# A change to a kernel

A Trainium2 kernel in raw Bass. Each change is traced through the code before it is run; then its result is given, and at the end why.

## The inputs

From the reference program:

~~~python
D_MODEL = 1024
BATCH = 1
SEQ = 2048
DEPTH = 1
CHUNK = 64
CONV_WIDTH = 3
D_CONV = D_MODEL
HEAD_DIM = 64
N_HEADS = D_MODEL // HEAD_DIM
D_RWKV = N_HEADS * HEAD_DIM
DECAY_RANK = 64
AAA_RANK = 64
VMIX_RANK = 32
GATE_RANK = 128
N_EXPERTS = 32
N_GROUPS = 8
EXPERTS_PER_GROUP = N_EXPERTS // N_GROUPS
TOP_K = 2
D_EXPERT = 512
M_BLK = 128
NORM_EPS = 1e-6
LN_X_EPS = 64e-5
N_PLAIN = 3 * D_CONV + 2 * D_MODEL
N_SHIFT = 3 * D_RWKV + DECAY_RANK + AAA_RANK + GATE_RANK
N_IN = N_PLAIN + N_SHIFT
kernel_name = 'hybrid_conv_rwkv7_grouped_moe_trunk'
_drawn_inputs = setup_inputs
def setup_inputs(seed: int = 0) -> dict:
    key = jax.random.key(seed)
    ks = jax.random.split(key, 32)
    f32 = jnp.float32
    nrm = lambda k, shape, scale: jax.random.normal(k, shape, f32) * scale
    inv = lambda n: float(n) ** -0.5
    return {
        'x': nrm(ks[0], (BATCH, SEQ, D_MODEL), 1.0),
        'c': nrm(ks[1], (BATCH, D_MODEL), 1.0),
        'w_ada': nrm(ks[2], (DEPTH, D_MODEL, 6 * D_MODEL), 0.5 * inv(D_MODEL)),
        'b_ada': nrm(ks[3], (DEPTH, 6 * D_MODEL), 0.01),
        'norm1_gain': 1.0 + nrm(ks[4], (DEPTH, D_MODEL), 0.05),
        'norm2_gain': 1.0 + nrm(ks[5], (DEPTH, D_MODEL), 0.05),
        'w_in': nrm(ks[6], (DEPTH, D_MODEL, N_IN), inv(D_MODEL)),
        'token_mu': jax.random.uniform(ks[7], (DEPTH, N_SHIFT), f32),
        'conv_w': nrm(ks[8], (DEPTH, CONV_WIDTH, D_CONV), inv(CONV_WIDTH)),
        'w0': jnp.linspace(-6.0, -1.0, D_RWKV, dtype=f32)[None, :] + nrm(ks[9], (DEPTH, D_RWKV), 0.1),
        'decay_up': nrm(ks[10], (DEPTH, DECAY_RANK, D_RWKV), 0.1 * inv(DECAY_RANK)),
        'a0': nrm(ks[11], (DEPTH, D_RWKV), 0.1),
        'aaa_up': nrm(ks[12], (DEPTH, AAA_RANK, D_RWKV), 0.5 * inv(AAA_RANK)),
        'gate_up': nrm(ks[13], (DEPTH, GATE_RANK, D_RWKV), inv(GATE_RANK)),
        'k_k': 0.85 + nrm(ks[14], (DEPTH, D_RWKV), 0.05),
        'k_a': 1.0 + nrm(ks[15], (DEPTH, D_RWKV), 0.05),
        'r_k': nrm(ks[16], (DEPTH, N_HEADS, HEAD_DIM), 0.1),
        'ln_x_w': 1.0 + nrm(ks[17], (DEPTH, D_RWKV), 0.05),
        'ln_x_b': nrm(ks[18], (DEPTH, D_RWKV), 0.01),
        'vmix_down': nrm(ks[19], (DEPTH - 1, D_MODEL, VMIX_RANK), inv(D_MODEL)),
        'vmix_up': nrm(ks[20], (DEPTH - 1, VMIX_RANK, D_RWKV), inv(VMIX_RANK)),
        'v0': nrm(ks[21], (DEPTH - 1, D_RWKV), 0.1),
        'w_out': nrm(ks[22], (DEPTH, D_MODEL, D_MODEL), inv(D_MODEL)),
        'w_router': nrm(ks[23], (D_MODEL, N_EXPERTS), inv(D_MODEL)),
        'router_bias': nrm(ks[24], (N_EXPERTS,), 0.01),
        'w_expert_in': nrm(ks[25], (DEPTH, N_EXPERTS, D_MODEL, 2 * D_EXPERT), inv(D_MODEL)),
        'w_expert_out': nrm(ks[26], (DEPTH, N_EXPERTS, D_EXPERT, D_MODEL), inv(D_EXPERT)),
        'final_gain': 1.0 + nrm(ks[27], (D_MODEL,), 0.05),
    }
def setup_inputs(seed=0):
    import zlib
    import numpy as np
    out = dict(_drawn_inputs(seed))
    spreads = {}
    factors = {'decay_up': 8.0,
     'a0': 4.535,
     'k_k': 4.097,
     'k_a': 3.375,
     'ln_x_w': 3.959,
     'ln_x_b': 34.188}
    for name, (base, spread) in spreads.items():
        noise = np.random.default_rng([zlib.crc32(name.encode()), seed]).standard_normal(out[name].shape)
        drawn = base * np.exp(spread * noise) if base else spread * noise
        out[name] = __import__('jax').numpy.asarray(drawn.astype(out[name].dtype))
    for name, factor in factors.items():
        out[name] = (out[name] * factor).astype(out[name].dtype)
    return out
~~~

## The kernel

This version passes the check below. Parts that the changes do not touch are left out, as marked.

~~~python
import math
from contextlib import ExitStack
import concourse.bass as bass
from concourse import mybir
F32 = mybir.dt.float32
I32 = mybir.dt.int32
U32 = mybir.dt.uint32
ALU = mybir.AluOpType
ACT = mybir.ActivationFunctionType
AX = mybir.AxisListType
ds = bass.ds
P = 128
D = 1024
KT = D // P
T = 2048
G = 512
NG = T // G
C = 64
NC = G // C
STEPS = KT * NG
NTILE = T // P
HD = 64
NE = 32
NGRP = 8
EPG = NE // NGRP
DE = 512
NB = 64
# ... lines 28 to 55 left out
NUSE = len(PLAN)
ON_ACT = [u for u in PLAN if u[0] == "TR"]
ON_DVE = [u for u in PLAN if u[0] != "TR"]
def build(nc, io, out):
    ctx = ExitStack()
    with ctx:
        names = """consts_ready c_sig cond_ready par_rows par_T par_ready ada_done ada_row ada_T mod_ready xn_ready rw_in
        parq_step rank_done rank_carry rank_scaled rank_mixed rank_out rank_saved cleared ups_in gate_in wa_in gd_in
        par_step zdec_done zaaa_done sgT_done cum_done norm_done center_done var_done gup_done bonus_done
        proj_done sg_ready a_ready carry_saved sgT_copied ksq_ready norm_max rk_ready rkbd_ready kk_ready
# ... lines 66 to 72 stand in the diff
        ada_trip""".split()
        S = {n: ctx.enter_context(nc.semaphore(n)) for n in names}
        by_slot = "ada_w x_in mT_in x5_in x1_out xn2_out we_in xg_in y_out y8_in x8_in o_out".split()
        SL = {n: [ctx.enter_context(nc.semaphore(f"{n}{s}")) for s in range(2)] for n in by_slot}
        w_in_sem = [ctx.enter_context(nc.semaphore(f"w_{n}_in")) for n, _ in COLS]
        def sb(stack, name, shape, dt=F32):
            return stack.enter_context(nc.sbuf_tensor(name, shape, dt))
        def dram(name, shape, dt=F32):
            return nc.dram_tensor(name, shape, dt, kind="Internal").ap()
        rank_s = dram("rank_s", [2, P, T])
        merged_s = dram("merged_s", [D, T])
# ... lines 84 to 90 stand in the diff
        M0, M1 = banks[2], banks[3]
        SA, SB, SC, SD = banks[4], banks[5], banks[6], banks[7]
        RING = [SD, SA, SB, SC]
        ident = sb(ctx, "ident", [P, P])
        ones_bd = sb(ctx, "ones_bd", [P, P])
        center = sb(ctx, "center", [P, P])
        tri = sb(ctx, "tri", [P, P])
        mN = sb(ctx, "mN", [P, 192])
        m0n = sb(ctx, "m0n", [P, P])
        m0Tn = sb(ctx, "m0Tn", [P, P])
        mlev = sb(ctx, "mlev", [P, 5, P])
        PT = sb(ctx, "PT", [P, NQ, KT])
        PT2 = sb(ctx, "PT2", [P, 18])
        om2 = sb(ctx, "om2", [P, 2])
        adaT = sb(ctx, "adaT", [P, 48])
        modc = sb(ctx, "modc", [P, 4, KT])
        epsc = sb(ctx, "epsc", [P, 4])
        nz = sb(ctx, "nz", [P, NG])
        main = ctx.enter_context(ExitStack())
        p1 = ExitStack()
# ... lines 111 to 113 left out
        csig = sb(p1, "csig", [P, KT])
        cond = sb(p1, "cond", [P, KT])
        adaw = sb(p1, "adaw", [P, 2, KT, 512])
        adarow = sb(p1, "adarow", [1, 48 * P])
        ada48 = sb(p1, "ada48", [48, P])
        iop = sb(p1, "iop", [P, P], I32)
        iof = sb(p1, "iof", [P, P], I32)
# ... lines 121 to 127 left out
        p1.close()
        hT = sb(main, "hT", [P, KT, T])
        p2 = ExitStack()
# ... lines 131 to 133 left out
        p3 = ExitStack()
        wrank = sb(p3, "wrank", [P, KT, 256])
# ... lines 136 to 138 left out
        p3.close()
        p2.close()
        p4 = ExitStack()
        w = sb(p4, "w", [P, 8, KT, P])
# ... lines 143 to 179 left out
        St = sb(p4, "St", [P, 2, P])
        pcs = sb(p4, "pcs", [P, NC])
        p4.close()
        main.close()
        rk = sg
        yc, rs = yT, sq
        sgT = Pinv
        rn = cg
        g1b = sb(ctx, "g1b", [P, D])
        g2b = sb(ctx, "g2b", [P, D])
# ... lines 190 to 195 stand in the diff
        x5 = sb(p5, "x5", [P, 2, D])
        x1t = sb(p5, "x1t", [P, 2, D])
        xn2 = sb(p5, "xn2", [P, 2, D])
        sq5 = sb(p5, "sq5", [P, D])
        st5 = sb(p5, "st5", [P, 2, 4])
        h2T = sb(p5, "h2T", [P, 2, KT, P])
        wr = sb(p5, "wr", [P, KT, NE])
# ... lines 203 to 231 stand in the diff
        xg = sb(p7, "xg", [P, 2, D])
        idxs = sb(p7, "idxs", [P, 2], U32)
        xT = sb(p7, "xT", [P, 2, KT, P])
        gsig = sb(p7, "gsig", [P, 2, DE])
        actb = sb(p7, "actb", [P, 2, DE])
        aT = sb(p7, "aT", [P, 2, DE])
        ysb = sb(p7, "ysb", [P, 2, D])
        p7.close()
        p8 = ExitStack()
        ya = sb(p8, "ya", [P, 2, D])
        yb = sb(p8, "yb", [P, 2, D])
        x8 = sb(p8, "x8", [P, 2, D])
        c8 = sb(p8, "c8", [P, 2, D])
        o8 = sb(p8, "o8", [P, 2, D])
        sq8 = sb(p8, "sq8", [P, D])
        st8 = sb(p8, "st8", [P, 2, 4])
        dix = sb(p8, "dix", [P, 2, 2], U32)
        wdx = sb(p8, "wdx", [P, 2, 2])
        p8.close()
        block = ctx.enter_context(nc.Block())
# ... lines 252 to 261 left out
        e_in = io["w_expert_in"]
        e_out = io["w_expert_out"]
# ... lines 264 to 289 left out
        def _(sp):
# ... lines 291 to 302 left out
            for n in range(12):
                if n >= 2:
                    sp.wait_ge(S["ada_done"], n - 1)
                sp.dma_start(adaw[:, n % 2], w_ada[:, :, 512 * n:512 * n + 512]).then_inc(SL["ada_w"][n % 2], 16)
# ... lines 307 to 313 left out
            def load_x(n, s):
                if not last_pair_free(n):
                    sp.wait_ge(S["tr_done"], (n - 2) * 2 + 2)
                sp.dma_start(xt[:, s], x_rows[ds(n * P, P), :]).then_inc(SL["x_in"][s], 16)
# ... lines 318 to 327 left out
            def load_col(j, ct):
                sp.dma_start(w[:, j], w_cols[:, :, ds(ct * P + COLS[j][1], P)]).then_inc(w_in_sem[j], 16)
            def load_ups(ct):
                sp.dma_start(UP[0:64, 0, :], io["decay_up"][0, :, ds(ct * P, P)]).then_inc(S["ups_in"], 16)
                sp.dma_start(UP[64:128, 1, :], io["aaa_up"][0, :, ds(ct * P, P)]).then_inc(S["ups_in"], 16)
            def load_gate(ct):
                sp.dma_start(UP[:, 2, :], io["gate_up"][0, :, ds(ct * P, P)]).then_inc(S["gate_in"], 16)
# ... lines 335 to 341 left out
            def load_step(ct, g, final=False):
# ... lines 343 to 354 left out
                if not first(i):
                    sp.wait_ge(S["merged_ready"], i)
                    pct, pg = (ct, g - 1) if g else (ct - 1, NG - 1)
                    sp.dma_start(merged_s[ds(pct * P, P), pg * G:pg * G + G], mg[:, :]).then_inc(S["merged_out"], 16)
# ... lines 359 to 369 left out
            with sp.Fori(1, KT - 1) as ct:
                for g in range(NG):
                    load_step(ct, g)
            for g in range(NG):
                load_step(KT - 1, g, final=g == NG - 1)
            sp.wait_ge(S["merged_ready"], STEPS)
            sp.dma_start(merged_s[(KT - 1) * P:, (NG - 1) * G:], mg[:, :]).then_inc(S["merged_out"], 16)
            sp.wait_ge(S["merged_out"], 16 * STEPS)
# ... lines 378 to 383 left out
            sp.dma_start(brow5[0:1, 3 * D:3 * D + NE], io["router_bias"].rearrange("(o n) -> o n", o=1))\
                .then_inc(S["bcast_rows"], 16)
            mview = merged_s.rearrange("(k p) t -> p k t", p=P)
            def load5(n, s):
# ... lines 388 to 390 left out
                sp.dma_start(mT[:, s], mview[:, :, ds(n * P, P)]).then_inc(SL["mT_in"][s], 16)
                sp.dma_start(x5[:, s], x_rows[ds(n * P, P), :]).then_inc(SL["x5_in"][s], 16)
            def store5(n, s):
                sp.wait_ge(S["x1_ready"], n + 1)
                sp.dma_start(x1_s[ds(n * P, P), :], x1t[:, s]).then_inc(SL["x1_out"][s], 16)
                sp.wait_ge(S["xn2_ready"], n + 1)
                sp.dma_start(xn2_s[ds(n * P, P), :], xn2[:, s]).then_inc(SL["xn2_out"][s], 16)
            load5(0, 0)
            load5(1, 1)
            with sp.Fori(1, NTILE // 2) as h:
                for s in range(2):
                    store5(h * 2 + s - 2, s)
# ... lines 403 to 413 stand in the diff
                    sp.wait_ge(S["y2_done"], n - 1)
                e = sp.value_load(blk[0:1, ds(n, 1)], min_val=0, max_val=NE - 1)
                sp.dma_start(WI[:, s], e_in[0, ds(e, 1), :, :].rearrange("e (k p) n -> p (e k) n", p=P))\
                    .then_inc(SL["we_in"][s], 16)
                sp.dma_start(WO[:, s], e_out[0, ds(e, 1), :, :].rearrange("e (k p) n -> p (e k) n", p=P))\
                    .then_inc(SL["we_in"][s], 16)
            def store_y(n, s):
                sp.wait_ge(S["y_act"], n + 1)
                sp.wait_ge(S["y_dve"], n + 1)
                sp.dma_start(y_s[ds(n * P, P), :], ysb[:, s]).then_inc(SL["y_out"][s], 16)
            load_expert(0, 0)
            load_expert(1, 1)
            with sp.Fori(1, NB // 2) as h:
                for s in range(2):
                    load_expert(h * 2 + s, s)
                    store_y(h * 2 + s - 2, s)
            for s in range(2):
                store_y(NB - 2 + s, s)
            def load8(n, s):
                if not (isinstance(n, int) and n < 2):
                    sp.wait_ge(S["x2_ready"], n - 1)
                sp.dma_start(x8[:, s], x1_s[ds(n * P, P), :]).then_inc(SL["x8_in"][s], 16)
            def store8(n, s):
                sp.wait_ge(S["o_ready"], n + 1)
                sp.dma_start(out_rows[ds(n * P, P), :], o8[:, s]).then_inc(SL["o_out"][s], 16)
            for s in range(2):
                sp.wait_ge(SL["y_out"][s], 16 * NB // 2)
# ... lines 441 to 448 left out
            for s in range(2):
                sp.wait_ge(SL["o_out"][s], 16 * NTILE // 2)
        @block.gpsimd
        def _(pool):
            nc.gpsimd.memset(ident[:, :], 0.0).then_inc(S["patterns"], 1)
            nc.gpsimd.memset(low[:, :], 1.0).then_inc(S["patterns"], 1)
            nc.gpsimd.memset(upp[:, :], 1.0).then_inc(S["patterns"], 1)
            nc.gpsimd.iota(iop[:, :], pattern=[[0, P]], base=0, channel_multiplier=1).then_inc(S["patterns"], 1)
            nc.gpsimd.iota(iof[:, :], pattern=[[1, P]], base=0, channel_multiplier=0).then_inc(S["patterns"], 1)
            pool.wait_ge(S["patterns"], 5)
            nc.gpsimd.affine_select(out=ident[:, :], in_=ident[:, :], compare_op=ALU.not_equal, fill=1.0, base=0,
                                    pattern=[[-1, P]], channel_multiplier=1).then_inc(S["patterns"], 1)
            nc.gpsimd.affine_select(out=low[:, :], in_=low[:, :], compare_op=ALU.is_gt, fill=0.0, base=0,
# ... lines 462 to 476 stand in the diff
                           allow_small_or_imprecise_dtypes=True).then_inc(S["patterns"], 1)
            nc.gpsimd.memset(sut[:, :], 1.0).then_inc(S["patterns"], 1)
            nc.gpsimd.memset(onesq[:, :], 1.0).then_inc(S["patterns"], 1)
            pool.wait_ge(S["patterns"], 15)
# ... lines 481 to 491 stand in the diff
            for s in range(2):
                pool.wait_ge(SL["xn2_out"][s], 16 * NTILE // 2)
            def gather(n, s):
                if not (isinstance(n, int) and n < 2):
                    pool.wait_ge(SL["xg_in"][s], (n // 2) * 16)
                    pool.wait_ge(S["tr_done"], 4 * NTILE + (n - 1) * 2)
                nc.gpsimd.tensor_copy(idxs[:, s:s + 1], IDX[:, ds(n, 1)]).then_inc(S["index_col"], 1)
                pool.wait_ge(S["index_col"], n + 1)
                nc.gpsimd.tensor_tensor(gate[:, 0:1], gate[:, 1:2], gate[:, 1:2], ALU.add)
                pool.indirect_dma_start(out=xg[:, s], out_offset=None, in_=xn2_s,
                                        in_offset=bass.IndirectOffsetOnAxis(idxs[:, s:s + 1], 0))\
                    .then_inc(SL["xg_in"][s], 16)
            gather(0, 0)
            gather(1, 1)
            with pool.Fori(1, NB // 2) as h:
                for s in range(2):
                    gather(h * 2 + s, s)
            for s in range(2):
                pool.wait_ge(SL["y_out"][s], 16 * NB // 2)
            def gather8(n, s):
                if not (isinstance(n, int) and n < 2):
                    pool.wait_ge(S["y12"], n - 1)
                    pool.wait_ge(S["index_col"], NB + n - 1)
                nc.gpsimd.tensor_copy(dix[:, s, :], dest[:, :, ds(n, 1)].rearrange("p a b -> p (a b)"))\
                    .then_inc(S["index_col"], 1)
                pool.wait_ge(S["index_col"], NB + n + 1)
                nc.gpsimd.tensor_tensor(gate[:, 0:1], gate[:, 1:2], gate[:, 1:2], ALU.add)
                pool.indirect_dma_start(out=ya[:, s], out_offset=None, in_=y_s,
                                        in_offset=bass.IndirectOffsetOnAxis(dix[:, s, 0:1], 0))\
                    .then_inc(SL["y8_in"][s], 16)
                pool.indirect_dma_start(out=yb[:, s], out_offset=None, in_=y_s,
                                        in_offset=bass.IndirectOffsetOnAxis(dix[:, s, 1:2], 0))\
                    .then_inc(SL["y8_in"][s], 16)
# ... lines 525 to 530 left out
        def _(pe):
            mm, tr = nc.tensor.matmul, nc.tensor.transpose
            pe.wait_ge(S["patterns"], 6)
            pe.wait_ge(S["par_rows"], 16 * 18)
            tr(PJ[0][:, 0:112], rows1[:, :], ident[0:112, 0:112])
            tr(PJ[1][:, 0:18], rows2[:, :], ident[0:18, 0:18]).then_inc(S["par_T"], 1)
            pe.wait_ge(S["cond_ready"], 1)
            for n in range(12):
                pe.wait_ge(SL["ada_w"][n % 2], 16 * (n // 2 + 1))
# ... lines 540 to 542 left out
                for k in range(KT):
                    ins = mm(bk[0:1, :], cond[:, k:k + 1], adaw[:, n % 2, k, :], start=k == 0, stop=k == KT - 1)
                ins.then_inc(S["ada_done"], 1)
            pe.wait_ge(S["ada_trip"], 32)
            tr(SA[:, 0:48], ada48[:, :], ident[0:48, 0:48]).then_inc(S["ada_T"], 1)
            def transpose_x(n, s):
# ... lines 549 to 551 left out
                for k in range(4):
                    ins = tr(PJ[0][:, k * P:k * P + P], xt[:, s, k * P:k * P + P], ident[:, :])
# ... lines 554 to 556 left out
                for k in range(4, 8):
                    ins = tr(PJ[1][:, (k - 4) * P:(k - 3) * P], xt[:, s, k * P:k * P + P], ident[:, :])
# ... lines 559 to 563 left out
            for g in range(NG):
                for m in range(2):
                    if g:
                        pe.wait_ge(S["rank_mixed"], 2 * (g - 1) + m + 1)
                    for k in range(KT):
                        ins = mm((M0, M1)[m][:, :], wrank[:, k, m * P:m * P + P], hT[:, k, g * G:g * G + G],
                                 start=k == 0, stop=k == KT - 1)
# ... lines 571 to 573 left out
            def zdec(i):
# ... lines 575 to 578 left out
                mm(M0[:, :], UP[:, 0, :], WAc[:, :], start=True, stop=True).then_inc(S["zdec_done"], 1)
            def zaaa(i):
                if not first(i):
                    pe.wait_ge(S["branch"], i * 3 - 1)
                mm(M1[:, :], UP[:, 1, :], WAc[:, :], start=True, stop=True).then_inc(S["zaaa_done"], 1)
            def sg_transposes(i):
                pe.wait_ge(S["sg_ready"], i + 1)
                for j in range(4):
                    ins = tr(M0[:, j * P:j * P + P], sg[:, j * P:j * P + P], ident[:, :])
                ins.then_inc(S["sgT_done"], 1)
            def cum(i):
                pe.wait_ge(S["sgT_copied"], i + 1)
                pe.wait_ge(S["a_ready"], i + 1)
                for j in range(4):
                    ins = mm(M1[:, j * P:j * P + P], sgT[:, j * P:j * P + P], tri[:, :], start=True, stop=True)
                ins.then_inc(S["cum_done"], 1)
            def norm(i):
                pe.wait_ge(S["ksq_ready"], i + 1)
                mm(M0[:, :], ones_bd[:, :], sq[:, :], start=True, stop=True).then_inc(S["norm_done"], 1)
            def gup(i):
# ... lines 599 to 604 left out
                mm(M1[:, :], UP[:, 2, :], GDc[:, :], start=True, stop=True).then_inc(S["gup_done"], 1)
            def bonus(i):
# ... lines 607 to 612 left out
                mm(M0[:, :], rkbd[:, :], rk[:, :], start=True, stop=True).then_inc(S["bonus_done"], 1)
            def centred(q):
                pe.wait_ge(S["yT_copied"], q + 1)
                mm(M1[:, :], center[:, :], yT[:, :], start=True, stop=True).then_inc(S["center_done"], 1)
            def variance(q):
                pe.wait_ge(S["yc_step"], q * 2 + 2)
                mm(M0[:, :], ones_bd[:, :], sq[:, :], start=True, stop=True).then_inc(S["var_done"], 1)
# ... lines 620 to 624 left out
            def proj(i, j, between):
# ... lines 626 to 630 left out
                for k in range(KT):
                    ins = mm(PJ[j % 2][:, :], w[:, j, k, :], hT[:, k, ds(group(i) * G, G)],
                             start=k == 0, stop=k == KT - 1)
                    if k == KT - 1:
# ... lines 635 to 637 left out
            def seq_x(q, c):
# ... lines 639 to 646 left out
                mm(SA[:, 0:P], GKb[:, c, 64:192], tok[:, 0, c, :], start=True, stop=False)
                mm(SA[:, 0:P], AR[:, c, 64:192], St[:, c % 2, :], start=False, stop=True).then_inc(S["x_done"], 1)
            def seq_u(q, c):
                pe.wait_ge(S["x_copied"], q * NC + c + 1)
                mm(SA[:, 0:P], Qm[:, c, :], xs[:, :], start=True, stop=True).then_inc(S["u_done"], 1)
            def seq_sy(q, c):
# ... lines 653 to 655 left out
                mm(SB[:, 0:P], tok[:, 2, c, :], tok[:, 0, c, :], start=True, stop=False)
                mm(SB[:, 0:P], tok[:, 1, c, :], ut[:, :], start=False, stop=True).then_inc(S["s_done"], 1)
                n = 128 if c < NC - 1 else 64
                y = SC[:, c * C:c * C + n]
                mm(y, tok[:, 0, c, :], GKb[:, c, 0:n], start=True, stop=False)
                mm(y, ut[:, :], LTb[:, c, 0:n], start=False, stop=False)
                mm(y, St[:, c % 2, :], AR[:, c, 0:n], start=False, stop=True).then_inc(S["y_done"], 1)
# ... lines 663 to 675 left out
            def grams(i):
                pe.wait_ge(S["operands"], i * 5 + 4)
                for n, u in enumerate(PLAN):
# ... lines 679 to 690 left out
                    if kind == "L":
                        for c in range(4 * b, 4 * b + 4):
                            ins = mm(bk[:, (c % 4) * P:(c % 4) * P + P], AR[:, c, 64:192], Bb[:, c, :],
                                     start=True, stop=True)
                    elif kind in ("LT", "GK"):
                        if u == ("GK", 0, 0, 0):
                            pe.wait_ge(S["operands"], i * 5 + 5)
                        for z in range(2):
                            c = 4 * b + 2 * h + z
                            ins = mm(bk[:, z * 192:z * 192 + 192], (Bb if kind == "LT" else Kb)[:, c, :],
                                     AR[:, c, :], start=True, stop=True)
                    elif kind == "TR":
                        if b == 0:
                            pe.wait_ge((S["V_written"], S["hats"], S["hats"])[lv], (i + 1, i * 2 + 1, i * 2 + 2)[lv])
                        for c in range(4 * b, 4 * b + 4):
                            ins = tr(bk[:, (c % 4) * P:(c % 4) * P + P], (Vb, Bb, Kb)[lv][:, c, :], ident[:, :])
                    else:
# ... lines 708 to 712 left out
                        for c in range(4 * b, 4 * b + 4):
                            ins = mm(bk[:, (c % 4) * P:(c % 4) * P + P],
# ... lines 715 to 740 left out
            with pe.Fori(1, STEPS) as i:
                step(i, i - 1)
            for c in range(NC):
                seq_x(STEPS - 1, c)
                seq_u(STEPS - 1, c)
                seq_sy(STEPS - 1, c)
            pe.wait_ge(S["branch"], STEPS * 3 - 1)
            centred(STEPS - 1)
            pe.wait_ge(S["branch"], STEPS * 3)
            variance(STEPS - 1)
            pe.wait_ge(S["bcast_rows"], 64)
            pe.wait_ge(S["cleared"], 9)
            pe.wait_ge(S["yc_step"], STEPS * 2)
            pe.wait_ge(S["rs_step"], STEPS * 2 - 1)
            for n in range(7):
                wd = 512 if n < 6 else NE
                if n >= 2:
                    pe.wait_ge(S["bcast_ready"], n - 1)
                mm(PJ[n % 2][:, 0:wd], ones_row[0:1, :], brow5[0:1, 512 * n:512 * n + wd], start=True, stop=True)\
# ... lines 760 to 762 left out
            def out_product(n, s):
                pe.wait_ge(SL["mT_in"][s], uses(n) * 16)
                if not (isinstance(n, int) and n < 2):
                    pe.wait_ge(S["mixed"], n - 1)
                for j in range(2):
                    for k in range(KT):
                        ins = mm(banks[2 * s + j][:, :], mT[:, s, k, :], wo[:, k, j * 512:j * 512 + 512],
                                 start=k == 0, stop=k == KT - 1)
                ins.then_inc(S["mix_done"], 1)
            def router(n, s):
                pe.wait_ge(S["xn2_ready"], n + 1)
                for half in range(2):
                    if not first(n):
                        pe.wait_ge((S["T_act"], S["T_dve"])[half], NTILE + n)
                    for k in range(4):
                        kk_ = 4 * half + k
                        ins = tr((SA, SB)[half][:, k * P:k * P + P], xn2[:, s, kk_ * P:kk_ * P + P], ident[:, :])
# ... lines 780 to 782 left out
                if not first(n):
                    pe.wait_ge(S["logit_copied"], n)
                for k in range(KT):
                    ins = mm(SC[:, 0:NE], h2T[:, s, k, :], wr[:, k, :], start=k == 0, stop=k == KT - 1)
                ins.then_inc(S["logit_done"], 1)
            out_product(0, 0)
            out_product(1, 1)
            router(0, 0)
            with pe.Fori(1, NTILE // 2) as h:
                out_product(h * 2, 0)
                router(h * 2 - 1, 1)
                out_product(h * 2 + 1, 1)
                router(h * 2, 0)
            router(NTILE - 1, 1)
            pe.wait_ge(S["rank_mm"], 1)
# ... lines 798 to 805 stand in the diff
                pe.wait_ge(SL["xg_in"][s], uses(n) * 16)
                for half in range(2):
                    if not first(n):
                        pe.wait_ge((S["T_act"], S["T_dve"])[half], 2 * NTILE + n)
                    for k in range(4):
                        kk_ = 4 * half + k
                        ins = tr(TX[half][:, k * P:k * P + P], xg[:, s, kk_ * P:kk_ * P + P], ident[:, :])
                    ins.then_inc(S["tr_done"], 1)
            def gate_up(n, s):
                pe.wait_ge(SL["we_in"][s], uses(n) * 32)
# ... lines 816 to 819 left out
                for j in range(2):
                    for k in range(KT):
                        ins = mm(GU[j][:, :], xT[:, s, k, :], WI[:, s, k, j * DE:j * DE + DE],
                                 start=k == 0, stop=k == KT - 1)
                ins.then_inc(S["gu_done"], 1)
            def act_T(n, s):
# ... lines 826 to 828 left out
                for k in range(4):
                    ins = tr(TA[:, k * P:k * P + P], actb[:, s, k * P:k * P + P], ident[:, :])
                ins.then_inc(S["actT_done"], 1)
            def down(n, s):
# ... lines 833 to 836 left out
                for j in range(2):
                    for k in range(DE // P):
                        ins = mm(Y2[j][:, :], aT[:, s, k * P:k * P + P], WO[:, s, k, j * 512:j * 512 + 512],
                                 start=k == 0, stop=k == DE // P - 1)
# ... lines 841 to 847 left out
            with pe.Fori(1, NB // 2) as h:
# ... lines 849 to 854 left out
            act_T(NB - 1, 1)
            down(NB - 1, 1)
        @block.scalar
        def _(act):
# ... lines 859 to 862 left out
            def norm_x(n, s):
                act.wait_ge(SL["x_in"][s], uses(n) * 16)
# ... lines 865 to 871 left out
            def evac_x(n):
                act.wait_ge(S["tr_done"], n * 2 + 1)
                for k in range(4):
                    ins = fn(hT[:, k, ds(n * P, P)], PJ[0][:, k * P:k * P + P], ACT.Identity,
# ... lines 876 to 925 left out
            def step(i, q):
# ... lines 927 to 935 left out
                fn(T3[:, :, 0:1], T3[:, :, G:G + 1], ACT.Copy, scale=nz[:, ds(group(i), 1)]).then_inc(S["carry_saved"], 1)
# ... lines 937 to 1004 left out
            with act.Fori(1, STEPS) as i:
                step(i, i - 1)
            for c in range(NC):
                seq(STEPS - 1, c)
            copy_y(STEPS - 1)
            act.wait_ge(S["post_step"], STEPS * 4 - 7)
            centre(STEPS - 1)
            rstd(STEPS - 1)
# ... lines 1013 to 1021 left out
            def evac5(n, s):
# ... lines 1023 to 1028 left out
                fn(aff[:, ds(n * NE, NE)], SC[:, 0:NE], ACT.Copy).then_inc(S["logit_copied"], 1)
# ... lines 1030 to 1037 left out
            act.wait_ge(S["logit_copied"], NTILE)
            fn(aff[:, :], aff[:, :], ACT.Sigmoid).then_inc(S["aff_ready"], 1)
# ... lines 1040 to 1050 left out
            def y_half(n, s):
                act.wait_ge(S["y2_done"], n + 1)
                if not (isinstance(n, int) and n < 2):
                    act.wait_ge(SL["y_out"][s], (n // 2) * 16)
# ... lines 1055 to 1060 left out
            act.wait_ge(S["idx_ready"], 1)
# ... lines 1062 to 1067 left out
            with act.Fori(1, NB // 2) as h:
# ... lines 1069 to 1074 left out
            actT(NB - 1, 1)
            y_half(NB - 1, 1)
            def tile8(n, s):
                act.wait_ge(SL["y8_in"][s], uses(n) * 32)
# ... lines 1079 to 1081 left out
                fn(c8[:, s], ya[:, s], ACT.Copy, scale=wts[:, 0, ds(n, 1)]).then_inc(S["y1w"], 1)
# ... lines 1083 to 1090 left out
            for s in range(2):
                act.wait_ge(SL["y_out"][s], 16 * NB // 2)
            pairs(act, tile8)
        @block.vector
        def _(dve):
            V = nc.vector
            links = [0]
            def link(ins):
                links[0] += 1
                ins.then_inc(S["chain"], 1)
                dve.wait_ge(S["chain"], links[0])
# ... lines 1102 to 1106 left out
            dve.wait_ge(S["patterns"], 5)
            dve.wait_ge(S["patterns"], 8)
# ... lines 1109 to 1112 left out
            for lv in range(7):
                link(V.tensor_scalar(geq[:, lv, :], lx[:, :], float(2 ** lv), None, ALU.is_ge))
# ... lines 1115 to 1198 left out
            def post(q):
# ... lines 1200 to 1210 left out
                if not first(q):
                    dve.wait_ge(S["merged_out"], q * 16)
# ... lines 1213 to 1217 left out
            def start_seq(q):
                if not first(q):
                    dve.wait_ge(S["S_updated"], q * NC)
                V.tensor_scalar(St[:, 0, :], St[:, 0, :], nz[:, ds(group(q), 1)], None, ALU.mult)\
                    .then_inc(S["S_init"], 1)
                dve.wait_ge(S["S_init"], q + 1)
            def step(i, q):
# ... lines 1225 to 1229 left out
                V.tensor_copy(par[:, :], PT[:, :, ds(i // NG, 1)].rearrange("p a b -> p (a b)"))\
# ... lines 1231 to 1293 left out
                V.tensor_scalar(ub[:, 0:2], ub[:, G:G + 2], nz[:, ds(group(i), 1)], None, ALU.mult)\
# ... lines 1295 to 1321 left out
                for u in ON_DVE:
# ... lines 1323 to 1326 left out
                    def over(m, n=4):
                        return m.unsqueeze(1).to_broadcast([P, n, m.shape[1]])
# ... lines 1329 to 1342 left out
                    if kind == "L":
                        wait_evac(dve, i, u)
                        V.tensor_tensor(Tm[:, cs, :], Tm[:, cs, :], over(ident[:, :]), ALU.add)\
                            .then_inc(S["T_seeded"], 1)
                    if kind == "LT" and h == 1:
# ... lines 1348 to 1351 left out
                        V.tensor_tensor(Qm[:, cs, :], Qm[:, cs, :], over(ident[:, :]), ALU.add)\
                            .then_inc(S["Q_seeded"], 1)
                    if u == ("Q", 1, 1, 0):
                        dve.wait_ge(S["operands"], i * 5 + 2)
                        dve.wait_ge(S["operands"], i * 5 + 4)
                        V.tensor_tensor(Bb[:, :, :], Bb[:, :, :],
                                        pcs[:, :].unsqueeze(2).to_broadcast([P, NC, P]), ALU.mult)\
                            .then_inc(S["hats"], 1)
                    if u == ("Q", 2, 1, 0):
                        dve.wait_ge(S["operands"], i * 5 + 5)
                        V.tensor_tensor(Kb[:, :, :], Kb[:, :, :],
                                        pcs[:, :].unsqueeze(2).to_broadcast([P, NC, P]), ALU.mult)\
                            .then_inc(S["hats"], 1)
            step(0, None)
            with dve.Fori(1, STEPS) as i:
                step(i, i - 1)
            link(V.tensor_copy(parQ[:, :], par[:, :]))
            start_seq(STEPS - 1)
            for c in range(NC):
                S_update(STEPS - 1, c)
            dve.wait_ge(S["branch"], STEPS * 3 - 2)
            dve.wait_ge(S["branch"], STEPS * 3 - 1)
            dve.wait_ge(S["branch"], STEPS * 3)
            post(STEPS - 1)
            V.memset(ones_row[0:1, :], 1.0).then_inc(S["cleared"], 1)
            for n in range(7):
                dve.wait_ge(S["bcast_done"], n + 1)
                dst = [g1b, g1b, g2b, g2b, fgb, fgb, biasb][n]
                wd, at_ = (512, 512 * (n % 2)) if n < 6 else (NE, 0)
                V.tensor_copy(dst[:, at_:at_ + wd], PJ[n % 2][:, 0:wd]).then_inc(S["bcast_ready"], 1)
            dve.wait_ge(S["bcast_ready"], 7)
            def residual(n, s):
                dve.wait_ge(S["mix_done"], n + 1)
                if not (isinstance(n, int) and n < 2):
                    dve.wait_ge(SL["x1_out"][s], (n // 2) * 16)
# ... lines 1387 to 1393 left out
                dve.wait_ge(SL["x5_in"][s], uses(n) * 16)
                V.tensor_tensor(x1t[:, s], x1t[:, s], x5[:, s], ALU.add).then_inc(S["x1_ready"], 1)
            def scale5(n, s):
                dve.wait_ge(S["rstd"], NTILE + n + 1)
                if not (isinstance(n, int) and n < 2):
                    dve.wait_ge(S["tr_done"], 2 * NTILE + (n - 1) * 2)
                    dve.wait_ge(SL["xn2_out"][s], (n // 2) * 16)
# ... lines 1401 to 1418 left out
            dve.wait_ge(S["aff_ready"], 1)
            dve.wait_ge(S["patterns"], 16)
            for s in range(2):
                dve.wait_ge(SL["xn2_out"][s], 16 * NTILE // 2)
                dve.wait_ge(SL["x1_out"][s], 16 * NTILE // 2)
            TT, TS, RED = V.tensor_tensor, V.tensor_scalar, V.tensor_reduce
            (sel, masked, eq, oh1, oh2, tmp, both, rank, tot, posn) = lg
            def e3(t):
                return t[:, :].rearrange("p (n e) -> p n e", e=NE)
            def g3(t):
                return t[:, :].rearrange("p (n g) -> p n g", g=NGRP)
            def pick(t, m):
                return t[:, :].rearrange("p (x m) -> p x m", m=EPG)[:, :, m]
            def bc(t, k):
                return t.unsqueeze(2).to_broadcast([P, t.shape[1], k])
            link(TT(e3(sel), e3(aff), biasb[:, :].unsqueeze(1).to_broadcast([P, NTILE, NE]), ALU.add))
            for d, a, b, op in ((0, 0, 1, ALU.max), (1, 0, 1, ALU.min), (2, 2, 3, ALU.max), (3, 2, 3, ALU.min)):
                link(TT(s8[d][:, :], pick(sel, a), pick(sel, b), op))
            link(TT(s8[4][:, :], s8[0][:, :], s8[2][:, :], ALU.max))
            link(TT(s8[5][:, :], s8[0][:, :], s8[2][:, :], ALU.min))
            link(TT(s8[6][:, :], s8[1][:, :], s8[3][:, :], ALU.max))
            link(TT(s8[5][:, :], s8[5][:, :], s8[6][:, :], ALU.max))
            link(TT(s8[4][:, :], s8[4][:, :], s8[5][:, :], ALU.add))
            link(RED(s16[0][:, :], g3(s8[4]), AX.X, ALU.max))
            link(TT(g3(s8[5]), g3(s8[4]), bc(s16[0][:, :], NGRP), ALU.is_equal))
            link(TT(s8[5][:, :], s8[5][:, :], revg[:, :], ALU.mult))
            link(RED(s16[0][:, :], g3(s8[5]), AX.X, ALU.max))
            link(TT(g3(s8[6]), g3(s8[5]), bc(s16[0][:, :], NGRP), ALU.is_equal))
            link(TS(s8[7][:, :], s8[6][:, :], 3e38, -3e38, ALU.mult, ALU.add))
            grp = sel[:, :].rearrange("p (x m) -> p x m", m=EPG)
            msk = masked[:, :].rearrange("p (x m) -> p x m", m=EPG)
            link(TT(msk, grp, bc(s8[6][:, :], EPG), ALU.mult))
            link(TT(msk, msk, bc(s8[7][:, :], EPG), ALU.add))
            for j, oh in ((0, oh1), (1, oh2)):
                link(RED(s16[1][:, :], e3(masked), AX.X, ALU.max))
                link(TT(e3(eq), e3(masked), bc(s16[1][:, :], NE), ALU.is_equal))
                link(TT(eq[:, :], eq[:, :], reve[:, :], ALU.mult))
                link(RED(s16[1][:, :], e3(eq), AX.X, ALU.max))
                link(TT(e3(oh), e3(eq), bc(s16[1][:, :], NE), ALU.is_equal))
                link(TT(tmp[:, :], oh[:, :], aff[:, :], ALU.mult))
                link(RED(s16[2 + j][:, :], e3(tmp), AX.X, ALU.add))
                if j == 0:
                    link(TS(tmp[:, :], oh[:, :], -3e38, None, ALU.mult))
                    link(TT(masked[:, :], masked[:, :], tmp[:, :], ALU.add))
            link(TT(s16[4][:, :], s16[2][:, :], s16[3][:, :], ALU.add))
            link(V.reciprocal(s16[5][:, :], s16[4][:, :]))
            link(TT(wts[:, 0, :], s16[2][:, :], s16[5][:, :], ALU.mult))
            link(TT(wts[:, 1, :], s16[3][:, :], s16[5][:, :], ALU.mult))
            TT(both[:, :], oh1[:, :], oh2[:, :], ALU.add).then_inc(S["rank_mm"], 1)
            dve.wait_ge(S["rank_mm"], 2)
            link(V.tensor_copy(rank[:, :], PJ[0][:, :]))
            link(V.tensor_copy(tot[:, :], PJ[1][:, :]))
            for n in range(1, NTILE):
                link(TT(tot[:, n * NE:n * NE + NE], tot[:, n * NE:n * NE + NE], tot[:, n * NE - NE:n * NE], ALU.add))
            link(TT(rank[:, NE:], rank[:, NE:], tot[:, 0:RW - NE], ALU.add))
            size = tot[:, RW - NE:]
            link(TS(e32[0][:, 0:NE], size, float(P - 1), None, ALU.add))
            link(V.tensor_copy(e32i[:, :], e32[0][:, 0:NE]))
            link(TS(e32i[:, :], e32i[:, :], 7, None, ALU.arith_shift_right))
            link(V.memset(e32[1][:, 0:32], 0.0))
            link(V.tensor_copy(e32[1][:, 32:64], e32i[:, :]))
            link(V.memset(e32[2][:, 0:32], 0.0))
            src, dst = e32[1], e32[2]
# ... lines 1482 to 1487 stand in the diff
                link(TT(tmp[:, :], posn[:, :], oh[:, :], ALU.mult))
# ... lines 1489 to 1500 stand in the diff
                if not (isinstance(n, int) and n < 2):
                    dve.wait_ge(S["gu_done"], n - 1)
                for k in range(4):
                    ins = V.tensor_scalar(xT[:, s, 4 + k, :], banks[5][:, k * P:k * P + P],
                                          modc[:, 2, 4 + k:5 + k], modc[:, 3, 4 + k:5 + k], ALU.mult, ALU.add)
                ins.then_inc(S["T_dve"], 1)
            def swiglu(n, s):
                dve.wait_ge(S["sig_ready"], n + 1)
                V.tensor_tensor(gsig[:, s], banks[0][:, :], gsig[:, s], ALU.mult).then_inc(S["silu_ready"], 1)
                dve.wait_ge(S["silu_ready"], n + 1)
# ... lines 1511 to 1513 left out
            def y_half(n, s):
                dve.wait_ge(S["y2_done"], n + 1)
                if not (isinstance(n, int) and n < 2):
                    dve.wait_ge(SL["y_out"][s], (n // 2) * 16)
# ... lines 1518 to 1523 left out
            with dve.Fori(1, NB // 2) as h:
# ... lines 1525 to 1529 left out
            y_half(NB - 1, 1)
            for s in range(2):
                dve.wait_ge(SL["y_out"][s], 16 * NB // 2)
            def tile8(n, s):
                dve.wait_ge(S["y1w"], n + 1)
                V.scalar_tensor_tensor(out=c8[:, s], in0=yb[:, s], scalar=wts[:, 1, ds(n, 1)], in1=c8[:, s],
# ... lines 1536 to 1539 left out
                dve.wait_ge(SL["x8_in"][s], uses(n) * 16)
                V.tensor_tensor(c8[:, s], c8[:, s], x8[:, s], ALU.add).then_inc(S["x2_ready"], 1)
            def out8(n, s):
                dve.wait_ge(S["rstd"], 2 * NTILE + n + 1)
                if not (isinstance(n, int) and n < 2):
                    dve.wait_ge(SL["o_out"][s], (n // 2) * 16)
# ... lines 1546 to 1558 left out
def kernel(**inputs):
# ... lines 1560 to 1565 left out
    for name in _INS:
        a = _np.ascontiguousarray(inputs[name])
        arrays[f"in_{name}_dram"] = a
        io[name] = nc.dram_tensor(f"in_{name}_dram", a.shape, _mybir.dt.from_np(a.dtype), kind="ExternalInput").ap()
# ... lines 1570 to 1573 left out
~~~

## The check

Each version is built for the chip and then run in the instruction-level simulator with its race detector on. The run must end, and the outputs must be finite and agree with the reference within bounds. A version can fail by a data race, a semaphore race, a deadlock, NaN or inf, wrong values, a read of memory that it has not written, or a refusal by the build. The simulator fills memory that was never written with NaN and refuses most reads of bytes that still belong to an earlier tile.

## Change 1, to the kernel above

~~~diff
--- before.py
+++ after.py
@@ -66,7 +66,7 @@
         b_ready V_written ch_copied u_carry u_made cb_gated x_done u_done s_done y_done x_copied u_copied
         S_updated S_init yT_copied merged_ready merged_out gram_done gram_evac T_seeded Q_half Q_seeded
         tok_copied wo_in bcast_rows bcast_done bcast_ready mix_done mixed x1_ready xn2_ready logit_done
-        logit_copied aff_ready rank_mm tbl_out tbl_back tbl_T idx_ready dest_ready scat_out blk_ready
+        logit_copied aff_ready rank_mm hot_ready idx_mm idx_ready dest_ready blk_ready
         gu_done sig_ready silu_ready act_ready actT_done actT_ready y2_done y_act y_dve y1w y12 y12g
         x2_ready o_ready shift_scaled shifted operands gates branch km_step rn_step P_step hats rs_step
         yc_step post_step conv_step sumsq ln_done rstd tr_done T_act T_dve index_col chain patterns
@@ -84,7 +84,6 @@
         x1_s = dram("x1_s", [T, D])
         xn2_s = dram("xn2_s", [T, D])
         ada_s = dram("ada_s", [48, P])
-        tbl_s = dram("tbl_s", [NB * P, 1])
         y_s = dram("y_s", [NB * P, D])
         banks = [ctx.enter_context(nc.psum_tensor(f"bank{i}", [P, 512], F32)) for i in range(8)]
         PJ = banks[0:2]
@@ -190,6 +189,20 @@
         fgb = sb(ctx, "fgb", [P, D])
         biasb = sb(ctx, "biasb", [P, NE])
         aff = sb(ctx, "aff", [P, NTILE * NE])
+        dest = sb(ctx, "dest", [P, 2, NTILE], U32)
+        wts = sb(ctx, "wts", [P, 2, NTILE])
+        gate = sb(ctx, "gate", [P, 2])
+        IDX = sb(ctx, "IDX", [P, NB], U32)
+        blk = sb(ctx, "blk", [1, NB], I32)
+        pc = ExitStack()
+        RW = NTILE * NE
+        revg = sb(pc, "revg", [P, NTILE * NGRP])
+        reve = sb(pc, "reve", [P, RW])
+        sut = sb(pc, "sut", [P, P])
+        onesq = sb(pc, "onesq", [P, P])
+        tid = sb(pc, "tid", [P, NTILE])
+        lane = sb(pc, "lane", [P, P])
+        bidx = sb(pc, "bidx", [1, NB, NE])
         p5 = ExitStack()
         wo = sb(p5, "wo", [P, KT, D])
         mT = sb(p5, "mT", [P, 2, KT, P])
@@ -203,29 +216,22 @@
         ones_row = sb(p5, "ones_row", [1, P])
         brow5 = sb(p5, "brow5", [1, 3 * D + NE])
         p5.close()
-        dest = sb(ctx, "dest", [P, 2, NTILE], U32)
-        wts = sb(ctx, "wts", [P, 2, NTILE])
-        gate = sb(ctx, "gate", [P, 2])
-        IDX = sb(ctx, "IDX", [P, NB], U32)
-        blk = sb(ctx, "blk", [1, NB], I32)
         p6 = ExitStack()
-        RW = NTILE * NE
         lg = [sb(p6, f"lg{i}", [P, RW]) for i in range(10)]
         s8 = [sb(p6, f"s8_{i}", [P, NTILE * NGRP]) for i in range(8)]
         s16 = [sb(p6, f"s16_{i}", [P, NTILE]) for i in range(6)]
         e32 = [sb(p6, f"e32_{i}", [P, 64]) for i in range(6)]
         e32i = sb(p6, "e32i", [P, NE], I32)
-        revg = sb(p6, "revg", [P, NTILE * NGRP])
-        reve = sb(p6, "reve", [P, RW])
-        sut = sb(p6, "sut", [P, P])
-        onesq = sb(p6, "onesq", [P, P])
-        tid = sb(p6, "tid", [P, NTILE])
-        tblz = sb(p6, "tblz", [NB, P])
-        tblr = sb(p6, "tblr", [NB, P])
-        bidx = sb(p6, "bidx", [1, NB, NE])
         bcmp = sb(p6, "bcmp", [1, NB, NE])
         bf = sb(p6, "bf", [1, NB])
+        hiI = sb(p6, "hiI", [P, 2, NTILE], U32)
+        loI = sb(p6, "loI", [P, 2, NTILE], U32)
+        hiF = sb(p6, "hiF", [P, 2, NTILE])
+        loF = sb(p6, "loF", [P, 2, NTILE])
+        hotP = [sb(p6, f"hotP{j}", [P, NTILE, P]) for j in range(2)]
+        hotB = [sb(p6, f"hotB{j}", [P, NTILE, NB]) for j in range(2)]
         p6.close()
+        pc.close()
         p7 = ExitStack()
         WI = sb(p7, "WI", [P, 2, KT, 2 * DE])
         WO = sb(p7, "WO", [P, 2, DE // P, D])
@@ -403,11 +409,6 @@
                     load5(h * 2 + s, s)
             for s in range(2):
                 store5(NTILE - 2 + s, s)
-            sp.wait_ge(S["patterns"], 11)
-            sp.dma_start(tbl_s.rearrange("(b p) o -> b (p o)", p=P), tblz[:, :]).then_inc(S["tbl_out"], 16)
-            sp.wait_ge(S["scat_out"], 16 * 2 * NTILE)
-            sp.dma_start(tblr[:, :], tbl_s.rearrange("(b p) o -> b (p o)", p=P)).then_inc(S["tbl_back"], 16)
-            sp.wait_ge(S["idx_ready"], 1)
             sp.wait_ge(S["blk_ready"], 1)
             def load_expert(n, s):
                 if not (isinstance(n, int) and n < 2):
@@ -462,15 +463,13 @@
                                     pattern=[[-1, P]], channel_multiplier=1).then_inc(S["patterns"], 1)
             nc.gpsimd.affine_select(out=upp[:, :], in_=upp[:, :], compare_op=ALU.is_gt, fill=0.0, base=0,
                                     pattern=[[1, P]], channel_multiplier=-1).then_inc(S["patterns"], 1)
-            for s in range(2):
-                pool.wait_ge(SL["xn2_out"][s], 16 * NTILE // 2)
-                pool.wait_ge(SL["x1_out"][s], 16 * NTILE // 2)
-            pool.wait_ge(S["logit_copied"], NTILE)
+            pool.wait_ge(S["merged_out"], 16 * STEPS)
             nc.gpsimd.iota(revg[:, :].rearrange("p (n g) -> p n g", g=NGRP), pattern=[[0, NTILE], [-1, NGRP]],
                            base=NGRP, channel_multiplier=0, allow_small_or_imprecise_dtypes=True).then_inc(S["patterns"], 1)
             nc.gpsimd.iota(reve[:, :].rearrange("p (n e) -> p n e", e=NE), pattern=[[0, NTILE], [-1, NE]],
                            base=NE, channel_multiplier=0, allow_small_or_imprecise_dtypes=True).then_inc(S["patterns"], 1)
-            nc.gpsimd.memset(tblz[:, :], 0.0).then_inc(S["patterns"], 1)
+            nc.gpsimd.iota(lane[:, :], pattern=[[1, P]], base=0, channel_multiplier=0,
+                           allow_small_or_imprecise_dtypes=True).then_inc(S["patterns"], 1)
             nc.gpsimd.iota(tid[:, :], pattern=[[P, NTILE]], base=0, channel_multiplier=1,
                            allow_small_or_imprecise_dtypes=True).then_inc(S["patterns"], 1)
             nc.gpsimd.iota(bidx[0:1, :, :], pattern=[[1, NB], [0, NE]], base=0, channel_multiplier=0,
@@ -481,11 +480,6 @@
             nc.gpsimd.affine_select(out=sut[:, :], in_=sut[:, :], compare_op=ALU.is_gt, fill=0.0, base=0,
                                     pattern=[[1, P]], channel_multiplier=-1).then_inc(S["patterns"], 1)
             pool.wait_ge(S["dest_ready"], 1)
-            pool.wait_ge(S["tbl_out"], 16)
-            for n in range(NTILE):
-                for j in range(2):
-                    pool.indirect_dma_start(out=tbl_s, out_offset=bass.IndirectOffsetOnAxis(dest[:, j, n:n + 1], 0),
-                                            in_=tid[:, n:n + 1], in_offset=None).then_inc(S["scat_out"], 16)
             nc.gpsimd.memset(gate[:, :], 0.0).then_inc(S["patterns"], 1)
             pool.wait_ge(S["patterns"], 17)
             pool.wait_ge(S["idx_ready"], 1)
@@ -798,8 +792,12 @@
             pe.wait_ge(S["patterns"], 16)
             mm(PJ[0][:, :], sut[:, :], lg[6][:, :], start=True, stop=True)
             mm(PJ[1][:, :], onesq[:, :], lg[6][:, :], start=True, stop=True).then_inc(S["rank_mm"], 1)
-            pe.wait_ge(S["tbl_back"], 16)
-            tr(SD[:, 0:NB], tblr[:, :], ident[0:NB, 0:NB]).then_inc(S["tbl_T"], 1)
+            for j in range(2):
+                pe.wait_ge(S["hot_ready"], j + 1)
+                for n in range(NTILE):
+                    ins = mm(SD[:, 0:NB], hotP[j][:, n, :], hotB[j][:, n, :], start=j == 0 and n == 0,
+                             stop=j == 1 and n == NTILE - 1)
+            ins.then_inc(S["idx_mm"], 1)
             pe.wait_ge(S["idx_ready"], 1)
             GU, Y2, TX, TA = banks[0:2], banks[2:4], banks[4:6], banks[6]
             def rows_T(n, s):
@@ -1482,6 +1480,11 @@
             for sh in (1, 2, 4, 8, 16):
                 link(TT(dst[:, 32:64], src[:, 32:64], src[:, 32 - sh:64 - sh], ALU.add))
                 src, dst = dst, src
+            link(TT(bcmp[0:1, :, :], bidx[0:1, :, :], src[0:1, 32:64].unsqueeze(1).to_broadcast([1, NB, NE]),
+                     ALU.is_ge))
+            link(RED(bf[0:1, :], bcmp[0:1, :, :], AX.X, ALU.add))
+            link(TS(bf[0:1, :], bf[0:1, :], float(NE - 1), None, ALU.min))
+            V.tensor_copy(blk[0:1, :], bf[0:1, :]).then_inc(S["blk_ready"], 1)
             link(TS(e32[3][:, 0:NE], src[:, 31:63], float(P), None, ALU.mult))
             link(TT(e3(posn), e3(rank), e32[3][:, 0:NE].unsqueeze(1).to_broadcast([P, NTILE, NE]), ALU.add))
             for j, oh in ((0, oh1), (1, oh2)):
@@ -1489,12 +1492,17 @@
                 link(RED(s16[j][:, :], e3(tmp), AX.X, ALU.add))
                 link(V.tensor_copy(dest[:, j, :], s16[j][:, :]))
             V.tensor_copy(e32[4][0:1, 0:1], s16[0][0:1, 0:1]).then_inc(S["dest_ready"], 1)
-            link(TT(bcmp[0:1, :, :], bidx[0:1, :, :], src[0:1, 32:64].unsqueeze(1).to_broadcast([1, NB, NE]),
-                     ALU.is_ge))
-            link(RED(bf[0:1, :], bcmp[0:1, :, :], AX.X, ALU.add))
-            link(TS(bf[0:1, :], bf[0:1, :], float(NE - 1), None, ALU.min))
-            V.tensor_copy(blk[0:1, :], bf[0:1, :]).then_inc(S["blk_ready"], 1)
-            dve.wait_ge(S["tbl_T"], 1)
+            link(TS(hiI[:, :, :], dest[:, :, :], 7, None, ALU.logical_shift_right))
+            link(TS(loI[:, :, :], dest[:, :, :], P - 1, None, ALU.bitwise_and))
+            link(V.tensor_copy(hiF[:, :, :], hiI[:, :, :]))
+            link(V.tensor_copy(loF[:, :, :], loI[:, :, :]))
+            for j in range(2):
+                TT(hotP[j][:, :, :], lane[:, :].unsqueeze(1).to_broadcast([P, NTILE, P]), bc(loF[:, j, :], P),
+                   ALU.is_equal)
+                link(TT(hotB[j][:, :, :], lane[:, 0:NB].unsqueeze(1).to_broadcast([P, NTILE, NB]),
+                        bc(hiF[:, j, :], NB), ALU.is_equal))
+                TT(hotB[j][:, :, :], hotB[j][:, :, :], bc(tid[:, :], NB), ALU.mult).then_inc(S["hot_ready"], 1)
+            dve.wait_ge(S["idx_mm"], 1)
             V.tensor_copy(IDX[:, :], SD[:, 0:NB]).then_inc(S["idx_ready"], 1)
             def xT_half(n, s):
                 dve.wait_ge(S["tr_done"], 4 * NTILE + n * 2 + 2)
~~~

### Trace

1. Hunks in order.
 - Names: `tbl_out tbl_back tbl_T scat_out` go; `hot_ready idx_mm` come.
 - DRAM `tbl_s` goes.
 - `dest, wts, gate, IDX, blk` move ahead of p5. A new stack `pc` holds `revg, reve, sut, onesq, tid, lane, bidx`.
 - p6 loses those tiles, apart from `lane`, which is new, and `tblz, tblr`; it gains `hiI, loI, hiF, loF, hotP[2], hotB[2]`. `pc.close()` follows `p6.close()`, and p7 follows that.
 - SP: the wait on `patterns` 11, the table DMAs, and the waits on `scat_out` and `idx_ready` go. Only `blk_ready` 1 stays.
 - Pool: the waits on `xn2_out`, `x1_out`, `logit_copied` become `merged_out` 16*STEPS. `tblz` memset becomes `lane` iota.
 - Pool: `tbl_out` wait and 32 scatters go.
 - PE: the `tblr` transpose becomes 32 matmuls into SD (bank 7).
 - DVE: the `blk` block moves ahead of `posn`.
 - DVE: one-hots are built after `dest`; the wait becomes `idx_mm`.

2. Names. `hot_ready` is incremented by DVE once per j, and PE waits 1 then 2. `idx_mm` is incremented by the last matmul; DVE waits 1. No printed line still uses a removed name. No cycle forms, since PE needs only DVE work that precedes the `idx_mm` wait.

3. `patterns` count. Five setup instructions, then three selects, give 8. Then revg 9, reve 10, lane 11, tid 12, bidx 13, sut 14, onesq 15. `pool.wait_ge(S["patterns"], 15)` passes, the sut select makes 16, and the gate memset 17. DVE and PE both wait 16, so `lane`, `tid`, `bidx` and `sut` are written before their reads. Values and order on Pool are unchanged.

4. Do the earlier Pool writes land on live bytes? The pc tiles now lie outside p5, so residual and router work does not share their bytes. They do lie over the old p4/main area. `pool.wait_ge(S["merged_out"], 16 * STEPS)` demands the store of the last `mg`, which follows `merged_ready` from the last `post`. That needs the last `variance` and `rstd`. SP's own wait on `merged_out`, 16 * STEPS, precedes its printed p5 load of `brow5` in the same way. Some lines of `post` are left out, but nothing printed shows a p4 access beyond this point.

5. Index arithmetic. `dest` is a U32 slot from 0 to 8191. `hiI` = dest >> 7 ranges 0..63, `loI` = dest & 127 ranges 0..127. These are bit operations on an integer tile, and the Vector engine passes raw bits there. The copies to F32 are exact. `lane` compared with `loF[:, j, :]` broadcast has shape [128, 16, 128]; with `hiF` it has [128, 16, 64]. Shapes agree.

6. Matmul: SD[p, b] = sum over token rows of hotP[row, p] * hotB[row, b], where hotB carries `tid`. Each slot receives at most one token, so a sum has one nonzero term, and empty slots give 0, as `tblz` did. Output is 64 fp32 columns, 256 bytes of one bank. Start is set only at j=0, n=0, so the first clears the bits and overwrites; the other 31 accumulate. DVE reads SD only after `idx_mm`. The group is complete then.

7. hotP has no increment of its own. The hotB compare behind it is linked, and the later multiply increments `hot_ready`; the Trainium skill's VectorE and PSUM pages describe the DVE queue as strict FIFO, with the next operation held for the pipeline flush, but warn that this does not make same-engine read-after-write safe. Here the reader of hotP is PE, after two later DVE operations, one of them waited on. hotB's own rewrite follows its link. j=1 uses separate tiles, so PE reading j=0 is not disturbed.

8. What now holds back the expert loads? SP's path after the last `store5` is `sp.wait_ge(S["blk_ready"], 1)`, then `load_expert(0, 0)` and `load_expert(1, 1)`. For n = 0 and 1 the guard `if not (isinstance(n, int) and n < 2)` skips the `y2_done` wait. `value_load` reads `blk`, in ctx and complete. Next comes `sp.dma_start(WI[:, s], ...)`. Is WI free at that moment?

9. Placement. p6 and pc are both closed before p7 opens, so WI starts where `revg` started. Bytes per partition from that base: revg 0–512, reve to 2560, sut to 3072, onesq to 3584, tid to 3648, lane to 4160, bidx to 12352, then lg[0..9] to 32832. p6 holds 20480 + 4096 + 384 + 1536 + 128 + 8192 + 256 + 512 + 16384 + 8192 = 60160, ending at 72512. WI is 2*8*1024*4 = 65536 bytes: slot 0 covers 0–32768, slot 1 covers 32768–65536. WO slot 0 covers 65536–81920. Padding would shift these edges slightly but would not separate them.

10. What does DVE still do after `V.tensor_copy(blk[0:1, :], bf[0:1, :]).then_inc(S["blk_ready"], 1)`? In the new order: the `e32[3]` multiply, `posn` from `rank`, the products with `oh` (oh1 is lg[3], about 18496–20544), the reductions, `dest`, the shifts, then reads of `lane` (3648–4160) and `tid` (3584–3648), writes of `hotP` (47936–64320) and `hotB` (64320–72512). PE then reads all of hotP and hotB for 32 matmuls. All lie in bytes that the first two loads write.

11. Is there any order between them? Before the change `blk_ready` came after `dest`, and SP also waited `idx_ready`, which DVE raised after its SD copy. Both protections are gone: the wait is deleted and the increment has moved earlier. `idx_ready` still gates Pool and PE, not SP. The removed `scat_out` wait likewise covered `tid` and `dest`. Nothing on SP waits for `dest_ready`, `hot_ready` or `idx_mm`. The WI write is therefore unordered with the later DVE reads and writes and with the PE reads.

12. Remaining place: Pool's gathers into `xg`, beyond 98304 bytes, wait `idx_ready` 1 and retain both `xn2_out` waits. That side is closed. Space shrinks nothing critical: pc plus p6 is far below p7's roughly 132 KiB.

13. Forecast. Arithmetic, counts and matmuls hold up. The fault is the expert weight DMA released by the early `blk_ready` into bytes still used as `lane`, `tid`, `rank`, `oh1`, `hotP` and `hotB`. The missing order exists on every schedule, so the race detector should report it first; corrupted indices and wrong values would be the later consequence.

Verdict before the run: it fails with a data race (chance of passing: 4 in 100).

### Result

The version failed with a data race.

~~~text
RaceCondition: Single-core race (core 0)
WRITE(WI) without proper synchronization with prior op READ(lg7) which is DVE instruction #3220, but this WRITE is only synchronized with DVE instructions through #3218. The current op is SDMA packets on HWDGE queue of SP (qSPDynamicHW) engines 0,1,2,3,4,5,6,7,8,9,10,11,12,13,14,15 (#311 on engine 0).
Prior Instruction I-4438 : DVE TensorTensor wait:S[chain]>=107 out=[dt.float32@lg9_set:[[512, 128], [1, 512]]] in=[dt.float32@lg7_set:[[512, 128], [1, 512]], dt.float32@e32_3_set:[[64, 128], [0, 16], [1, 32]]] op=AluOpType.add  update:S[chain]++1
Current Instruction I-459 :  SP DMACopy out=[dt.float32@WI_set:[[16384, 128], [1024, 8], [1, 1024]], R64[SP_bcreg0_lo:SP_bcreg0_hi]] in=[dt.float32@in_w_expert_in_dram_set:R[SP_tmp_457][[1024, 128], [131072, 8], [1, 1024]], R64[SP_bcreg0_lo:SP_bcreg0_hi]] queue=qSPDynamicHW mode=Copy oob_is_err=True cce_op=AluOpType.bypass single_packet=False ant_dge_precooked=True  update:S[we_in0]+=16
~~~

## Trying a fix

Step 11 found it. The message's current op is the WI load on we_in0, synchronized only through DVE #3218; prior #3220 is the posn add reading lg7 (rank) and e32_3. SP needs idx_ready back, since that increment follows posn, both one-hots and idx_mm.

~~~diff
--- before.py
+++ after.py
@@ -411,4 +411,5 @@
                 store5(NTILE - 2 + s, s)
             sp.wait_ge(S["blk_ready"], 1)
+            sp.wait_ge(S["idx_ready"], 1)
             def load_expert(n, s):
                 if not (isinstance(n, int) and n < 2):
~~~

The IDX copy raises idx_ready after idx_mm, hence after all 32 matmuls and the earlier DVE work on pc and p6 tiles, so both expert slots are free. SP finishes its xn2 and x1 stores beforehand, and nothing before idx_ready needs the expert loads, so no cycle arises. The remaining risk is a second fault in the integer operations, the one-hots or the accumulated indices, none of which had run before the stop. Chance of passing: 88 in 100.

The patched version passed the check.

The run confirms that `idx_ready` orders the first loads behind the routing work; the patched version was not run on a chip. The patch cures the fault. It gives up the early start of the expert loads, which again wait for the index build, while the one-hot matmuls stay. The `blk_ready` wait is now implied, as DVE raises it earlier. The stack placement is another place to mend: `WI` and `WO` would have to lie clear of the `pc` and `p6` tiles. That was not tried.

## Why change 1 failed

A reused byte needs an order, here carried by semaphores, between its last read or write by an engine and the DMA that overwrites it. The rule comes from the code and the message. In the passing kernel SP's `idx_ready` wait kept the expert loads behind the whole table round trip. A chip would be exposed too: the Trainium skill's architecture page has the engines running in parallel and synchronizing only through semaphores, so routing data could be overwritten (not run).

The trace in hindsight. The trace's forecast was right. Steps 8 to 11 decided it and hold on the skipped guard for n = 0 and 1, the shared bytes and the lost `idx_ready` wait. Step 10 lists `rank` among the later reads, and that is the read reported.

Step 10 overreaches in one item: `dest` is in `ctx`, so its bytes are not among those that the first two loads write.

Step 4 rested partly on left-out lines of `post` and of the old tiles' uses. The failing result reported no fault there. The patched version keeps the same Pool wait and the one-hot matmuls, and it ran clean in the simulator.

To carry over. When a ready signal is moved earlier or a wait is deleted so that loads start sooner, list the loads' destination bytes and every later access to the closed stacks beneath them. Then find the semaphore that orders each one.
